# A change to a kernel

A Trainium2 kernel in Tile. Each change is traced through the code before it is run; then its result is given, and at the end why.

## The inputs

From the reference program:

~~~python
D_MODEL = 2048
BATCH = 1
SEQ = 256
DEPTH = 1
GRID_W = 64
HEAD_DIM = 128
NA_HEADS = 8
NA_WIDTH = NA_HEADS * HEAD_DIM
NA_WIN_ROWS = 8
NA_WIN_COLS = 16
DIFF_HEADS = 4
DIFF_QK_DIM = HEAD_DIM
DIFF_V_DIM = 2 * HEAD_DIM
DIFF_QK_WIDTH = DIFF_HEADS * 2 * DIFF_QK_DIM
DIFF_WIDTH = DIFF_HEADS * DIFF_V_DIM
MIX_WIDTH = NA_WIDTH + DIFF_WIDTH
IN_WIDTH = 3 * NA_WIDTH + 2 * DIFF_QK_WIDTH + DIFF_WIDTH
D_FF = -(-8 * D_MODEL // (3 * 256)) * 256
REL_BUCKETS = 32
REL_MAX_DIST = 128
Q_BLOCK = 128
LN_EPS = 1e-5
DEEPNORM_ALPHA = (2.0 * DEPTH) ** 0.25
DEEPNORM_BETA = (8.0 * DEPTH) ** -0.25
kernel_name = "hybrid_natten_diffattn_deepnorm_encoder"
_drawn_inputs = setup_inputs
def setup_inputs(seed: int = 0) -> dict:
    key = jax.random.key(seed)
    ks = jax.random.split(key, 20)
    f32 = jnp.float32
    beta = DEEPNORM_BETA
    col_scale = np.ones((IN_WIDTH,), dtype=np.float32)
    col_scale[2 * NA_WIDTH:3 * NA_WIDTH] = beta
    col_scale[IN_WIDTH - DIFF_WIDTH:] = beta
    w_in = jax.random.normal(ks[1], (DEPTH, D_MODEL, IN_WIDTH), f32) * (D_MODEL ** -0.5) * jnp.asarray(col_scale)
    return {
        'x': jax.random.normal(ks[0], (BATCH, SEQ, D_MODEL), f32),
        'ln_in_g': 1.0 + 0.02 * jax.random.normal(ks[2], (D_MODEL,), f32),
        'ln_in_b': 0.02 * jax.random.normal(ks[3], (D_MODEL,), f32),
        'w_in': w_in,
        'na_rpb': 0.1 * jax.random.normal(ks[4], (DEPTH, NA_HEADS, 2 * NA_WIN_ROWS - 1, 2 * NA_WIN_COLS - 1), f32),
        'lambda_q1': 0.1 * jax.random.normal(ks[5], (DEPTH, DIFF_QK_DIM), f32),
        'lambda_k1': 0.1 * jax.random.normal(ks[6], (DEPTH, DIFF_QK_DIM), f32),
        'lambda_q2': 0.1 * jax.random.normal(ks[7], (DEPTH, DIFF_QK_DIM), f32),
        'lambda_k2': 0.1 * jax.random.normal(ks[8], (DEPTH, DIFF_QK_DIM), f32),
        'diff_subln_g': 1.0 + 0.02 * jax.random.normal(ks[9], (DEPTH, DIFF_V_DIM), f32),
        'rel_bias_table': 0.1 * jax.random.normal(ks[10], (REL_BUCKETS, DIFF_HEADS), f32),
        'w_out': jax.random.normal(ks[11], (DEPTH, MIX_WIDTH, D_MODEL), f32) * (MIX_WIDTH ** -0.5) * beta,
        'ln1_g': 1.0 + 0.02 * jax.random.normal(ks[12], (DEPTH, D_MODEL), f32),
        'ln1_b': 0.02 * jax.random.normal(ks[13], (DEPTH, D_MODEL), f32),
        'w_gate': jax.random.normal(ks[14], (DEPTH, D_MODEL, D_FF), f32) * (D_MODEL ** -0.5) * beta,
        'w_up': jax.random.normal(ks[15], (DEPTH, D_MODEL, D_FF), f32) * (D_MODEL ** -0.5) * beta,
        'w_down': jax.random.normal(ks[16], (DEPTH, D_FF, D_MODEL), f32) * (D_FF ** -0.5) * beta,
        'ln2_g': 1.0 + 0.02 * jax.random.normal(ks[17], (DEPTH, D_MODEL), f32),
        'ln2_b': 0.02 * jax.random.normal(ks[18], (DEPTH, D_MODEL), f32),
    }
def setup_inputs(seed=0):
    import zlib
    import numpy as np
    out = dict(_drawn_inputs(seed))
    spreads = {}
    factors = {'na_rpb': 32.744,
     'lambda_k2': 7.165,
     'diff_subln_g': 22.679,
     'ln1_g': 7.96,
     'ln1_b': 7.7,
     'ln2_g': 7.858,
     'ln2_b': 8.027}
    for name, (base, spread) in spreads.items():
        noise = np.random.default_rng([zlib.crc32(name.encode()), seed]).standard_normal(out[name].shape)
        drawn = base * np.exp(spread * noise) if base else spread * noise
        out[name] = __import__('jax').numpy.asarray(drawn.astype(out[name].dtype))
    for name, factor in factors.items():
        out[name] = (out[name] * factor).astype(out[name].dtype)
    return out
~~~

## The kernel

This version passes the check below. Lines that stand in the diff are not repeated here, as marked.

~~~python
from contextlib import ExitStack
import numpy as np
import concourse.bass as bass
import concourse.tile as tile
from concourse import mybir
from concourse._compat import with_exitstack
F32 = mybir.dt.float32
F32R = mybir.dt.float32r
AF = mybir.ActivationFunctionType
ALU = mybir.AluOpType
AX = mybir.AxisListType
P = 128
S = 256
D = 2048
KT = D // P
DFF = 5632
NFC = DFF // 512
KF = DFF // P
NA_H = 8
DF_H = 4
GW = 64
ALPHA = 2.0 ** 0.25
EPS = 1e-5
# ... lines 24 to 60 stand in the diff
    tmp = ctx.enter_context(tc.tile_pool(name="tmp", bufs=2))
    slab = ctx.enter_context(tc.tile_pool(name="slab", bufs=46))
    dram = ctx.enter_context(tc.tile_pool(name="dram", bufs=1, space=bass.MemoryType.DRAM))
    ps_acc = ctx.enter_context(tc.tile_pool(name="ps_acc", bufs=6, space=bass.MemoryType.PSUM))
    ps_side = ctx.enter_context(tc.tile_pool(name="ps_side", bufs=2, space=bass.MemoryType.PSUM))
    uid = [0]
    def nm(s):
        uid[0] += 1
# ... lines 69 to 76 stand in the diff
    def load_x(t):
        for c in range(4):
            nc.sync.dma_start(chunk(h[t], c), A["x"][0, t * P : (t + 1) * P, c * 512 : (c + 1) * 512])
    def bcast_vec(ap):
        ts = [slot([P, 1024]) for _ in range(2)]
        for i in range(2):
            nc.gpsimd.dma_start(ts[i], ap[:, i * 1024 : (i + 1) * 1024].to_broadcast([P, 1024]))
        return ts
    units = []
    def add_group(name, ks, srcs, lhs):
        for i, k in enumerate(ks):
            units.append(dict(group=name, k=k, first=i == 0, last=i == len(ks) - 1, srcs=srcs, lhs=lhs))
    W_IN = A["w_in"][0]
    W_OUT = A["w_out"][0]
    W_G = A["w_gate"][0]
    W_U = A["w_up"][0]
    W_D = A["w_down"][0]
    hT, mixT, h1T, mid = {}, {}, {}, {}
    for name, off in (("dq", 3072), ("dk", 4096), ("dv", 5120), ("nq", 0), ("nk", 1024), ("nv", 2048)):
        add_group(name, range(KT), [W_IN[:, off : off + 1024]], hT)
    for n in range(2):
        add_group(("o", n), list(range(8, 16)) + list(range(8)), [W_OUT[:, n * 1024 : (n + 1) * 1024]], mixT)
    for c in range(NFC):
        add_group(("f", c), range(KT), [W_G[:, c * 512 : (c + 1) * 512], W_U[:, c * 512 : (c + 1) * 512]], h1T)
    for n in range(2):
        add_group(("d", n), range(KF), [W_D[:, n * 1024 : (n + 1) * 1024]], mid)
    U = len(units)
    raw, wh, wl = {}, {}, {}
    def load(u):
        if u >= U:
            return
        r = slot([P, 1024])
        raw[u] = r
        k, srcs = units[u]["k"], units[u]["srcs"]
        w = 1024 // len(srcs)
        for i, src in enumerate(srcs):
            nc.sync.dma_start(r[:, i * w : (i + 1) * w], src[k * P : (k + 1) * P, :])
    def split_hi(u):
        wh[u] = slot([P, 1024], F32R)
# ... lines 116 to 123 stand in the diff
            split_lo(u)
    acc = {}
# ... lines 126 to 132 stand in the diff
        xl = xl[:, t * P : (t + 1) * P]
        st, sp = un["first"], un["last"]
        hi, lo = wh[u], wl[u]
        nc.tensor.matmul(a0, xh, hi[:, :512], start=st, stop=False)
        nc.tensor.matmul(a1, xh, hi[:, 512:], start=st, stop=False)
        nc.tensor.matmul(a0, xh, lo[:, :512], start=False, stop=False)
        nc.tensor.matmul(a1, xh, lo[:, 512:], start=False, stop=False)
        nc.tensor.matmul(a0, xl, hi[:, :512], start=False, stop=sp)
        nc.tensor.matmul(a1, xl, hi[:, 512:], start=False, stop=sp)
# ... lines 142 to 159 stand in the diff
            stats[key] = small.tile([P, 4, 6], F32, tag="stats", name=nm("stats"))
        nc.vector.bn_stats(stats[key][:, c, :], src)
    def rsqrt(dst, src, mul, post=None):
        nc.gpsimd.tensor_scalar(dst, src, mul, EPS, op0=ALU.mult, op1=ALU.add)
        w = dst.shape[1]
        nc.gpsimd.tensor_tensor(dst, dst, mhalf if w == 1 else mhalf.to_broadcast([P, w]), op=ALU.pow)
        if post is not None:
            nc.gpsimd.tensor_scalar(dst, dst, post, 0.0, op0=ALU.mult, op1=ALU.add)
    def ln_end(key):
# ... lines 169 to 175 stand in the diff
        nc.vector.scalar_tensor_tensor(y, y, rstd[key], b, op0=ALU.mult, op1=ALU.add)
    def new_T(store, tiles, j):
        hi = slot([P, 4, S], F32R)
        lo = slot([P, 4, S], F32R)
        tiles[j] = (hi, lo)
        for i in range(4):
            store[4 * j + i] = (hi[:, i, :], lo[:, i, :])
    def pe_transpose4(nat):
        bk = bank()
# ... lines 185 to 191 stand in the diff
        bv = bk.rearrange("p (a b) -> p a b", b=P)
        hs, ls = hi[:, :, t * P : (t + 1) * P], lo[:, :, t * P : (t + 1) * P]
# ... lines 194 to 222 stand in the diff
    ident = const.tile([P, P], F32, name="ident")
    nc.scalar.dma_start(ident, A["c_ident"])
    load_x(0)
    load(0)
    load(1)
    load_x(1)
    for u in range(2, NPRE):
        load(u)
    mhalf = const.tile([P, 1], F32, name="mhalf")
    nc.gpsimd.memset(mhalf, -0.5)
# ... lines 233 to 240 stand in the diff
    g_in = [slot([P, 1024]) for _ in range(2)]
# ... lines 242 to 248 stand in the diff
    def spread_end(i):
        nc.scalar.copy(chunk(g_in if i < 4 else b_in, i % 4), rows.pop(i))
    ln_chunk(("in", 0), 0, chunk(h[0], 0))
    nc.vector.tensor_tensor(gbl, gbrow, gbh.bitcast(F32), op=ALU.subtract)
    for c in range(1, 4):
        ln_chunk(("in", 0), c, chunk(h[0], c))
    ln_end(("in", 0))
    for c in range(3):
        spread(c)
        spread(4 + c)
    for i in (0, 4, 1, 5, 2, 6):
# ... lines 260 to 287 stand in the diff
    nlam = const.tile([P, 1], F32, name="nlam")
    t5 = []
    def setup():
        onehot = slot([32, 512])
        nc.gpsimd.dma_start(onehot, A["c_onehot"])
        nc.gpsimd.dma_start(rel, A["rel_bias_table"])
        lv = slot([P, 4, P])
        for i, n in enumerate(("lambda_q1", "lambda_k1", "lambda_q2", "lambda_k2")):
            nc.gpsimd.dma_start(lv[:, i, :], A[n].to_broadcast([P, P]))
# ... lines 297 to 310 stand in the diff
                t5[qt],
                bass.AP(tensor=diag_d.tensor, offset=diag_d.offset + qt * P, ap=[[1, P], [512, DF_H], [1, S]]),
            )
        lp = small.tile([P, 2, P], F32, tag="lp", name="lp", bufs=1)
# ... lines 315 to 340 stand in the diff
            nc.vector.tensor_tensor_reduce(
                out=s[:, i, :],
                in0=bk[:, i * S : (i + 1) * S],
                in1=bias[i],
                scale=1.0,
                scalar=-3.0e38,
                op0=ALU.add,
                op1=ALU.max,
# ... lines 349 to 358 stand in the diff
        for kt in range(2):
            for qt in range(2):
                nc.tensor.transpose(
                    out=bk[:, kt * S + qt * P : kt * S + (qt + 1) * P],
# ... lines 363 to 370 stand in the diff
            yield None
        free[what] -= n
    def diff_head(hd):
        while have.get("dq", 0) < 4 or have.get("dk", 0) < 4 or "setup" not in have:
            yield None
# ... lines 376 to 416 stand in the diff
        rs = small.tile([P, 2], F32, tag="rs", name=nm("rs"))
# ... lines 418 to 424 stand in the diff
                nc.tensor.transpose(
                    out=bk[:, half * S + qt * P : half * S + (qt + 1) * P],
                    in_=o[:, qt, half * P : (half + 1) * P],
                    identity=ident,
                )
        j = 2 + hd // 2
        if j not in mixT_tiles:
            new_T(mixT, mixT_tiles, j)
        hi, lo = mixT_tiles[j]
        for half in range(2):
            i = 2 * (hd % 2) + half
            src = bk[:, half * S : (half + 1) * S]
            nc.scalar.activation(hi[:, i, :], src, AF.Copy, scale=subg[:, half : half + 1])
            nc.vector.scalar_tensor_tensor(
                lo[:, i, :], src, subg[:, half : half + 1], hi[:, i, :].bitcast(F32), op0=ALU.mult, op1=ALU.subtract
# ... lines 440 to 451 stand in the diff
                    offset=rpb.offset + hd * 15 * 31 + (7 - qr) * 31 - 48,
                    ap=[[1, GW], [31, 4], [1, GW]],
                ),
            )
# ... lines 456 to 465 stand in the diff
                nb[:, qt, :].rearrange("p (a b) -> p a b", b=GW)[:, :, ::-1],
                cap.rearrange("p (a b) -> p a b", b=GW),
# ... lines 468 to 500 stand in the diff
            new_T(mixT, mixT_tiles, j)
        hi, lo = mixT_tiles[j]
# ... lines 503 to 519 stand in the diff
        if name in ("dq", "dk", "nq", "nk"):
            nat = slot([P, 1024])
# ... lines 522 to 539 stand in the diff
            for i in range(2):
                y = chunk(h[t], 2 * n + i)
                nc.vector.scalar_tensor_tensor(y, y, ALPHA, a[i], op0=ALU.mult, op1=ALU.add)
                ln_chunk(("1", t), 2 * n + i, y)
            if n == 0 and t == 1:
                ln1["g"] = bcast_vec(A["ln1_g"])
# ... lines 546 to 562 stand in the diff
                ln2["g"] = bcast_vec(A["ln2_g"])
                ln2["b"] = bcast_vec(A["ln2_b"])
# ... lines 565 to 571 stand in the diff
        ln_chunk(("2", t), c, y)
# ... lines 573 to 610 stand in the diff
            f = u < NF0 or FFN <= u < FFN + NF1
            yield 0, u, f
# ... lines 613 to 623 stand in the diff
                yield 1, t1, False
                t1 += 1
    def last_steps():
        us = range(U - L2, U)
        for u in us:
            split(u)
            need(1, u)
        for i, a in enumerate(acc[1]):
            sl = slice(i * 512, i * 512 + 512)
            for u in us:
                xh, xl = (x[:, P:] for x in mid[units[u]["k"]])
                nc.tensor.matmul(a, xh, wh[u][:, sl], start=False, stop=False)
# ... lines 636 to 657 stand in the diff
def _constants():
    limits = [8, 12, 16, 23, 32, 46, 64, 91]
    onehot = np.zeros((32, 512), np.float32)
    for i in range(511):
        r = i - 255
        n = abs(r)
        b = n if n < 8 else 7 + sum(n >= x for x in limits)
        onehot[b + (16 if r > 0 else 0), 510 - i] = 1.0
    q = np.arange(128)[:, None] % GW
    k = np.arange(256)[None, :] % GW
    start = np.clip(q - 8, 0, GW - 16)
    cap = np.where((k >= start) & (k < start + 16), np.float32(3e38), np.float32(MASKED)).astype(np.float32)
    return {"c_onehot": onehot, "c_cap": cap, "c_ident": np.eye(128, dtype=np.float32)}
def kernel(**inputs):
    import concourse.bacc as _bacc
    import concourse.tile as _tile
    from concourse import mybir as _mybir
    from concourse.bass_utils import run_bass_kernel_spmd as _run
    nc = _bacc.Bacc("TRN2", target_bir_lowering=False, num_devices=1)
    arrays, args = {}, {}
    given = {name: np.ascontiguousarray(inputs[name]) for name in _INS}
    given["na_rpb"] = np.ascontiguousarray(inputs["na_rpb"][..., ::-1])
    given.update(_constants())
    for name, a in given.items():
        if a.ndim == 1:
            a = a.reshape(1, -1)
        arrays[f"in_{name}_dram"] = a
        args[name] = nc.dram_tensor(f"in_{name}_dram", a.shape, _mybir.dt.from_np(a.dtype), kind="ExternalInput").ap()
    out = nc.dram_tensor("out_0_dram", (1, S, D), F32, kind="ExternalOutput").ap()
    with _tile.TileContext(nc) as tc:
        layer_kernel(tc, args, out)
    r = _run(nc, [arrays], core_ids=[0])
    return r.results[0]["out_0_dram"]
~~~

## The check

Each version is built for the chip and then run in the instruction-level simulator with its race detector on. The run must end, and the outputs must be finite and agree with the reference within bounds. A version can fail by a data race, a semaphore race, a deadlock, NaN or inf, wrong values, a read of memory that it has not written, or a refusal by the build. The simulator fills memory that was never written with NaN and refuses most reads of bytes that still belong to an earlier tile. Tile gives a tile its slot at its first write; tiles of one tag take their slots in the order in which the code first writes them, while other ready work may be reordered; a deadlock over slots is found when the kernel is built.

## Change 1, to the kernel above

~~~diff
--- before.py
+++ after.py
@@ -24,37 +24,137 @@
 LAM_INIT = 0.8 - 0.6 * 1.0
 QSCALE = 128.0 ** -0.5
 MASKED = -1e30
+ALL = slice(None)
+SLACK = 0.2
+BACKLOG = 3.0
+SPARE = 1.5
+URGENT = 3
+class Engine:
+    def __init__(self, timed, engine, name):
+        self.timed, self.engine, self.name = timed, engine, name
+    def __getattr__(self, op):
+        def call(*args, **kw):
+            result = getattr(self.engine, op)(*args, **kw)
+            outs, ins = [], []
+            for i, (key, x) in enumerate([("", x) for x in args] + list(kw.items())):
+                if hasattr(x, "tensor") and hasattr(x, "ap"):
+                    (outs if key in ("out", "accum_out") or (i == 0 and not key) else ins).append(x)
+            self.timed.note(self.name, op, outs, ins)
+            return result
+        return call
+class Timed:
+    LATENCY = dict(pe=0.2, act=0.15, dve=0.13, pool=0.1, dma=1.2)
+    def __init__(self, nc):
+        self.nc = nc
+        self.clock = dict(pe=0.0, act=0.0, dve=0.0, pool=0.0, dma=0.7)
+        self.cells = {}
+        self.tensor = Engine(self, nc.tensor, "pe")
+        self.scalar = Engine(self, nc.scalar, "act")
+        self.vector = Engine(self, nc.vector, "dve")
+        self.gpsimd = Engine(self, nc.gpsimd, "pool")
+        self.sync = Engine(self, nc.sync, "sp")
+    def __getattr__(self, name):
+        return getattr(self.nc, name)
+    def times(self, ap):
+        name, dims = ap.tensor.name, list(ap.ap)
+        if name not in self.cells:
+            self.cells[name] = (np.zeros(64), np.zeros(64))
+        at = np.array([ap.offset % dims[0][0] if dims[0][0] > 0 else 0])
+        for step, num in dims[1:]:
+            at = np.add.outer(at, np.arange(num) * step).ravel()
+        return (*self.cells[name], np.unique(at // 64 % 64))
+    def ready(self, *aps):
+        return max([float(w[c].max()) for w, _, c in map(self.times, aps)], default=0.0)
+    def idle(self, *aps):
+        return max([float(max(w.max(), r.max())) for w, r, _ in map(self.times, aps)], default=0.0)
+    def note(self, name, op, outs, ins):
+        n = max(int(np.prod([c for _, c in list(x.ap)[1:]])) for x in outs + ins)
+        start = self.ready(*ins)
+        for w, r, c in map(self.times, outs):
+            start = max(start, float(r[c].max()), float(w[c].max()) if name != "pe" else 0.0)
+        if op == "dma_start":
+            dims = [c for _, c in list(outs[0].ap)]
+            rows = np.prod(dims[:-1])
+            end = max(self.clock["dma"], start) + float(max(rows * dims[-1] * 4 / 360e3, rows * 0.0026))
+            name = "dma"
+        else:
+            first = str(ins[0].dtype) if ins else ""
+            wide = any(bass.MemoryType.PSUM in str(getattr(x.tensor, "_space", "")) for x in ins)
+            m = int(np.prod([c for _, c in list(outs[0].ap)[1:]]))
+            if name == "pe":
+                cost = 0.107 if op == "transpose" else m / 2400 * (4 if first.endswith("float32") else 1) + 0.003
+            elif name == "act":
+                cost = 0.1 + n / 1200
+            elif name == "dve":
+                fast = op in ("tensor_scalar", "tensor_copy") and not wide
+                cost = 0.07 + n / (1920 if fast else 960)
+            else:
+                cost = 0.1 + n / 400
+            end = max(self.clock[name], start) + cost
+        self.clock[name] = end
+        for w, r, c in map(self.times, ins):
+            r[c] = np.maximum(r[c], end)
+        for w, r, c in map(self.times, outs):
+            w[c] = end + self.LATENCY[name]
+    def follows(self, tile, last):
+        self.times(tile)[1][:] = self.idle(last)
 class Side:
-    def __init__(self):
-        self.now = 0
+    def __init__(self, nc, banks):
+        self.nc, self.banks = nc, banks
         self.tasks = []
-    def add(self, gen, wait=1, first=False):
-        self.tasks.insert(0 if first else len(self.tasks), [self.now + abs(wait), wait > 0, gen])
-    def run(self):
-        self.now += 1
-        left = {True: 1, False: 2}
+    def add(self, gen, first=False):
+        task = [None, gen]
+        self.tasks.insert(0 if first else len(self.tasks), task)
+    def advance(self, task):
+        try:
+            task[0] = next(task[1])
+        except StopIteration:
+            self.tasks.remove(task)
+    def look(self):
         for task in list(self.tasks):
-            when, kind, gen = task
-            if when > self.now or not left[kind]:
-                continue
-            try:
-                wait = next(gen)
-            except StopIteration:
-                self.tasks.remove(task)
-                left[kind] -= 1
-                continue
-            if wait is not None:
-                left[kind] -= 1
-                task[0], task[1] = self.now + abs(wait), wait > 0
+            if task[0] is None:
+                self.advance(task)
+    def at(self, task):
+        engine, aps = task[0]
+        when = self.nc.ready(*aps)
+        return max(when, self.nc.idle(*self.banks[-2:-1])) if engine == "pe" else when
+    def elementwise(self, now, backlog):
+        for _ in range(4):
+            self.look()
+            done = False
+            for task in list(self.tasks):
+                if task[0] is None or task[0][0] == "pe":
+                    continue
+                clock = self.nc.clock[task[0][0]]
+                if clock < now + backlog and self.at(task) <= max(clock, now):
+                    self.advance(task)
+                    done = True
+            if not done:
+                return
+    def best(self):
+        self.look()
+        stages = [(self.at(t), i) for i, t in enumerate(self.tasks) if t[0] is not None and t[0][0] == "pe"]
+        if not stages:
+            return None, 1e9
+        now = self.nc.clock["pe"]
+        for when, i in stages:
+            if when + SLACK <= now:
+                return self.tasks[i], when
+        when, i = min(stages)
+        return self.tasks[i], when
     def drain_until(self, cond):
-        for _ in range(10000):
+        for _ in range(1000):
+            self.look()
             if cond():
                 return
-            self.run()
+            for task in list(self.tasks):
+                if task[0] is not None:
+                    self.advance(task)
+                    break
         raise RuntimeError("side work does not end")
 @with_exitstack
 def layer_kernel(ctx: ExitStack, tc: tile.TileContext, A: dict, out: bass.AP):
-    nc = tc.nc
+    nc = Timed(tc.nc)
     ctx.enter_context(tc.manual_schedule())
     const = ctx.enter_context(tc.tile_pool(name="const", bufs=1))
     small = ctx.enter_context(tc.tile_pool(name="small", bufs=4))
@@ -69,8 +169,24 @@
         return f"{s}_{uid[0]}"
     def slot(shape, dt=F32):
         return slab.tile(shape, dt, tag="slab", name=nm("sl"))
+    rings = {}
+    def ring(tag, bufs, shape=(P, 2, S), dt=F32):
+        tiles = rings.setdefault(tag, [])
+        tiles.append(tmp.tile(list(shape), dt, tag=tag, name=nm(tag), bufs=bufs))
+        if len(tiles) > bufs:
+            nc.follows(tiles[-1], tiles[-1 - bufs])
+        return tiles[-1]
+    banks, accs = [], []
     def bank():
-        return ps_side.tile([P, 512], F32, tag="side", name=nm("bk"))
+        banks.append(ps_side.tile([P, 512], F32, tag="side", name=nm("bk")))
+        if len(banks) > 2:
+            nc.follows(banks[-1], banks[-3])
+        return banks[-1]
+    def acc_bank():
+        accs.append(ps_acc.tile([P, 512], F32, tag="acc", name=nm("acc")))
+        if len(accs) > 6:
+            nc.follows(accs[-1], accs[-7])
+        return accs[-1]
     h = [[slot([P, 1024]) for _ in range(2)] for _ in range(2)]
     def chunk(ts, c):
         return ts[c // 2][:, (c % 2) * 512 : (c % 2) * 512 + 512]
@@ -116,8 +232,7 @@
         nc.scalar.activation(wh[u], raw[u], AF.Copy)
     def split_lo(u):
         wl[u] = slot([P, 1024], F32R)
-        engine = nc.gpsimd if on_pool(u) else nc.vector
-        engine.tensor_tensor(wl[u], raw[u], wh[u].bitcast(F32), op=ALU.subtract)
+        nc.vector.tensor_tensor(wl[u], raw[u], wh[u].bitcast(F32), op=ALU.subtract)
     def split(u):
         if u not in wh:
             split_hi(u)
@@ -126,7 +241,7 @@
     def mm_step(t, u):
         un = units[u]
         if un["first"]:
-            acc[t] = [ps_acc.tile([P, 512], F32, tag="acc", name=nm("acc")) for _ in range(2)]
+            acc[t] = [acc_bank() for _ in range(2)]
         a0, a1 = acc[t]
         xh, xl = un["lhs"][un["k"]]
         xh = xh[:, t * P : (t + 1) * P]
@@ -142,18 +257,21 @@
     def mm_step32(t, u, lhs):
         un = units[u]
         if un["first"]:
-            acc[t] = [ps_acc.tile([P, 512], F32, tag="acc", name=nm("acc")) for _ in range(2)]
+            acc[t] = [acc_bank() for _ in range(2)]
         for i, a in enumerate(acc[t]):
             nc.tensor.matmul(
                 a, lhs[un["k"]], raw[u][:, i * 512 : (i + 1) * 512], start=un["first"], stop=un["last"]
             )
     FFN = 8 * KT
-    POOL_PARTS = 3
     WARM = 14
-    NF0, NF1, L1, L2 = 8, 6, 5, 6
-    AHEAD, NPRE = 6, 7
-    def on_pool(u):
-        return u < NF0 + 4 and u % 2 == 0 or FFN <= u < FFN + NF1 + 6 and u % 2 == 0
+    NF0 = 8
+    NF1 = 6
+    L1 = 5
+    L2 = 6
+    R0 = 3
+    R1 = 8
+    AHEAD = 6
+    NPRE = 7
     stats, mv, rstd = {}, {}, {}
     def ln_chunk(key, c, src):
         if key not in stats:
@@ -169,7 +287,7 @@
         mv[key] = small.tile([P, 2], F32, tag="mv", name=nm("mv"))
         nc.vector.bn_aggr(mv[key], stats[key])
         rstd[key] = small.tile([P, 1], F32, tag="rstd", name=nm("rstd"))
-        rsqrt(rstd[key], mv[key][:, 1:2], 1.0)
+        nc.gpsimd.scalar_tensor_tensor(rstd[key], mv[key][:, 1:2], EPS, mhalf, op0=ALU.add, op1=ALU.pow)
     def ln_scale(key, y, g):
         nc.vector.scalar_tensor_tensor(y, y, mv[key][:, 0:1], g, op0=ALU.subtract, op1=ALU.mult)
     def ln_shift(key, y, b):
@@ -185,7 +303,7 @@
         for i in range(4):
             nc.tensor.transpose(out=bk[:, i * P : (i + 1) * P], in_=nat[:, i * P : (i + 1) * P], identity=ident)
         return bk
-    side = Side()
+    side = Side(nc, banks)
     have = {}
     hT_tiles, h1T_tiles, mid_tiles, mixT_tiles = {}, {}, {}, {}
     def evac_T(bk, hi, lo, t):
@@ -194,29 +312,45 @@
         nc.scalar.activation(hs, bv, AF.Copy)
         nc.vector.tensor_tensor(ls, bv, hs.bitcast(F32), op=ALU.subtract)
     whole = {"in": {}, "1": {}}
-    def ln_stage(key, t, c, g, b, store, tiles, n_whole):
-        if c not in tiles:
-            new_T(store, tiles, c)
-        bk = pe_transpose4(chunk(h[t], c))
-        if c < 3:
-            ln_scale((key, t), chunk(h[t], c + 1), chunk(g, c + 1))
-            ln_shift((key, t), chunk(h[t], c + 1), chunk(b, c + 1))
-        if t == 0 and 4 * c < n_whole:
-            f = tmp.tile([P, 4, P], F32, tag="nb", name=nm("f"))
-            nc.scalar.copy(f, bk.rearrange("p (a b) -> p a b", b=P))
-            hi, lo = tiles[c]
-            nc.gpsimd.tensor_copy(hi[:, :, :P], f)
-            nc.gpsimd.tensor_tensor(lo[:, :, :P], f, hi[:, :, :P].bitcast(F32), op=ALU.subtract)
-            for i in range(4):
-                whole[key][4 * c + i] = f[:, i, :]
-        else:
-            evac_T(bk, *tiles[c], t)
-        have[key, t, c] = 1
-    warm = tmp.tile([P, 512], mybir.dt.bfloat16, tag="s", name="warm", bufs=4)
+    def ln_side(key, t, g, b, store, tiles, n_whole):
+        def apply():
+            for c in range(4):
+                ln_scale((key, t), chunk(h[t], c), chunk(g, c))
+                ln_shift((key, t), chunk(h[t], c), chunk(b, c))
+                have[key, t, c, "norm"] = 1
+                yield "dve", []
+        side.add(apply(), first=True)
+        for c in range(4):
+            while (key, t, c, "norm") not in have:
+                yield None
+            yield "pe", [chunk(h[t], c)]
+            if c not in tiles:
+                new_T(store, tiles, c)
+            bk = pe_transpose4(chunk(h[t], c))
+            if t == 0 and 4 * c < n_whole:
+                f = ring("nb", 2, (P, 4, P))
+                nc.scalar.copy(f, bk.rearrange("p (a b) -> p a b", b=P))
+                for i in range(4):
+                    whole[key][4 * c + i] = f[:, i, :]
+                have[key, "whole", c] = 1
+                side.add(whole_split(key, c, f, tiles[c]))
+            else:
+                evac_T(bk, *tiles[c], t)
+                have[key, t, c] = 1
+    def whole_split(key, c, f, parts):
+        hi, lo = (x[:, :, :P] for x in parts)
+        while (key, 1, 3) not in have:
+            yield None
+        yield "act", [f]
+        nc.scalar.activation(hi, f, AF.Copy)
+        yield "dve", [hi]
+        nc.vector.tensor_tensor(lo, f, hi.bitcast(F32), op=ALU.subtract)
+        have[key, 0, c] = 1
+    warm = ring("s", 4, (P, 512), mybir.dt.bfloat16)
     nc.vector.memset(warm, 0.0)
     tiny = const.tile([P, 1], F32, name="tiny")
     nc.scalar.activation(tiny, warm[:, :1], AF.Identity)
-    gbrow = tmp.tile([P, 512], F32, tag="nb", name="gbrow")
+    gbrow = ring("nb", 2, (P, 512))
     nc.gpsimd.memset(gbrow, 0.0)
     for i, n in enumerate(("ln_in_g", "ln_in_b")):
         nc.scalar.dma_start(gbrow[i * 4 : (i + 1) * 4, :], A[n].rearrange("o (c n) -> (o c) n", n=512))
@@ -233,8 +367,9 @@
     bk = bank()
     for i in range(WARM):
         nc.tensor.matmul(bk, warm[:, :P], warm, start=True, stop=True)
-    gbh = tmp.tile([P, 512], F32R, tag="o", name="gbh")
-    gbl = tmp.tile([P, 512], F32R, tag="o", name="gbl")
+    nc.clock["pe"] *= 2
+    gbh = ring("o", 2, (P, 512), F32R)
+    gbl = ring("o", 2, (P, 512), F32R)
     nc.scalar.activation(gbh, gbrow, AF.Copy)
     pick = const.tile([P, 8], F32R, name="pick")
     nc.scalar.activation(pick, ident[:, :8], AF.Copy)
@@ -242,7 +377,7 @@
     b_in = [slot([P, 1024]) for _ in range(2)]
     rows = {}
     def spread(i):
-        rows[i] = ps_acc.tile([P, 512], F32, tag="acc", name=nm("row"))
+        rows[i] = acc_bank()
         p = pick[:, i : i + 1].to_broadcast([P, P])
         nc.tensor.matmul(rows[i], p, gbh, start=True, stop=False)
         nc.tensor.matmul(rows[i], p, gbl, start=False, stop=True)
@@ -260,28 +395,19 @@
         spread_end(i)
     spread(3)
     spread(7)
-    ln_scale(("in", 0), chunk(h[0], 0), chunk(g_in, 0))
-    ln_shift(("in", 0), chunk(h[0], 0), chunk(b_in, 0))
-    ln_stage("in", 0, 0, g_in, b_in, hT, hT_tiles, NF0)
+    side.add(ln_side("in", 0, g_in, b_in, hT, hT_tiles, NF0))
+    side.look()
     spread_end(3)
     spread_end(7)
-    ln_stage("in", 0, 1, g_in, b_in, hT, hT_tiles, NF0)
-    def ln_in_rest():
-        ln_stage("in", 0, 2, g_in, b_in, hT, hT_tiles, NF0)
-        yield 1
+    def ln_in_second():
         for i in range(4):
+            yield "dve", [chunk(h[1], i)]
             ln_chunk(("in", 1), i, chunk(h[1], i))
         ln_end(("in", 1))
-        ln_stage("in", 0, 3, g_in, b_in, hT, hT_tiles, NF0)
-        yield -1
-        ln_scale(("in", 1), chunk(h[1], 0), chunk(g_in, 0))
-        ln_shift(("in", 1), chunk(h[1], 0), chunk(b_in, 0))
-        yield 1
-        for c in range(4):
-            ln_stage("in", 1, c, g_in, b_in, hT, hT_tiles, NF0)
-            yield 1
-        side.add(setup(), 4)
-    side.add(ln_in_rest(), 1)
+        yield "dve", [mv["in", 1]]
+        yield from ln_side("in", 1, g_in, b_in, hT, hT_tiles, NF0)
+        side.add(setup())
+    side.add(ln_in_second())
     cap = const.tile([P, S], F32, name="cap")
     rel = const.tile([32, DF_H], F32, name="rel")
     subg = const.tile([P, 2], F32, name="subg")
@@ -297,14 +423,14 @@
         with nc.allow_non_contiguous_dma(reason="256 scalars"):
             nc.gpsimd.dma_start(subg, A["diff_subln_g"].rearrange("o (j p) -> p (o j)", p=P))
         nc.gpsimd.dma_start(cap, A["c_cap"])
-        yield 8
+        yield "pe", [rel, onehot]
         bk = bank()
         nc.tensor.matmul(bk[:DF_H, :], rel, onehot, start=True, stop=True)
         diag = small.tile([DF_H, 512], F32, tag="diag", name="diag", bufs=1)
         nc.vector.tensor_copy(diag, bk[:DF_H, :])
         diag_d = dram.tile([DF_H, 512], F32, name="diag_d")
         nc.gpsimd.dma_start(diag_d, diag)
-        yield -4
+        yield "dve", [diag]
         for qt in range(2):
             t5.append(slot([P, DF_H, S]))
             nc.gpsimd.dma_start(
@@ -315,26 +441,37 @@
         nc.vector.tensor_tensor(lp, lv[:, 0:4:2, :], lv[:, 1:4:2, :], op=ALU.mult)
         ls = const.tile([P, 2], F32, name="ls")
         nc.vector.reduce_sum(ls, lp, axis=AX.X)
-        yield -2
+        yield "act", [ls]
         nc.scalar.activation(ls, ls, AF.Exp)
-        yield -2
+        yield "dve", [ls]
         nc.vector.tensor_tensor(nlam, ls[:, 1:2], ls[:, 0:1], op=ALU.subtract)
         nc.vector.tensor_scalar(nlam, nlam, -LAM_INIT, None, op0=ALU.add)
         have["setup"] = 1
     qk = {}
     vt = {}
+    def split_out(dst, src):
+        hi, lo = dst
+        nc.scalar.activation(hi, src, AF.Copy)
+        nc.vector.tensor_tensor(lo, src, hi.bitcast(F32), op=ALU.subtract)
+    def mm3(out, x, y, start=True, stop=True):
+        (xh, xl), (yh, yl) = x, y
+        nc.tensor.matmul(out, xh, yh, start=start, stop=False)
+        nc.tensor.matmul(out, xh, yl, start=False, stop=False)
+        nc.tensor.matmul(out, xl, yh, start=False, stop=stop)
+    def cut(parts, *index):
+        return tuple(x[index] for x in parts)
     def qk_side(name, t, nat):
         for n in range(2):
             if (name, n) not in qk:
-                qk[name, n] = slot([P, 4, S])
-            bk = bank()
-            for i in range(4):
-                nc.tensor.transpose(out=bk[:, i * P : (i + 1) * P], in_=nat[:, n * 512 + i * P : n * 512 + (i + 1) * P], identity=ident)
-            nc.vector.tensor_copy(qk[name, n][:, :, t * P : (t + 1) * P], bk.rearrange("p (a b) -> p a b", b=P))
+                qk[name, n] = (slot([P, 4, S], F32R), slot([P, 4, S], F32R))
+            src = nat[:, n * 512 : (n + 1) * 512]
+            yield "pe", [src]
+            bk = pe_transpose4(src)
+            cols = slice(t * P, (t + 1) * P)
+            split_out(cut(qk[name, n], ALL, ALL, cols), bk.rearrange("p (a b) -> p a b", b=P))
             have[name] = have.get(name, 0) + 1
-            yield 2
     def heads(name, hm):
-        return qk[name, hm // 4][:, hm % 4, :]
+        return cut(qk[name, hm // 4], ALL, hm % 4, ALL)
     def softmax(s, bk, bias, sums):
         mx = small.tile([P, 2], F32, tag="mx", name=nm("mx"), bufs=8)
         for i in range(2):
@@ -349,10 +486,10 @@
                 accum_out=mx[:, i : i + 1],
             )
         nc.vector.tensor_scalar(mx, mx, -1.0, None, op0=ALU.mult)
-        yield -2
+        yield "act", [mx]
         for i in range(2):
             nc.scalar.activation(s[:, i, :], s[:, i, :], AF.Exp, bias=mx[:, i : i + 1], accum_out=sums[:, i : i + 1])
-        yield -2
+        yield "dve", [s, sums]
         nc.vector.reciprocal(sums, sums)
     def probs_T(blocks, dsts):
         bk = bank()
@@ -363,8 +500,8 @@
                     in_=blocks[qt][:, kt * P : (kt + 1) * P],
                     identity=ident,
                 )
-        nc.scalar.copy(dsts[0], bk[:, :S])
-        nc.vector.tensor_copy(dsts[1], bk[:, S:])
+        for kt in range(2):
+            split_out(dsts[kt], bk[:, kt * S : (kt + 1) * S])
     free = dict(s=4, o=2, nb=2)
     def take(what, n):
         while free[what] < n:
@@ -376,41 +513,40 @@
         yield from take("s", 2)
         w = []
         for qt in range(2):
+            yield "pe", [x for n in ("dq", "dk") for m in range(2) for x in heads(n, 2 * hd + m)]
             bk = bank()
             for m in range(2):
-                nc.tensor.matmul(
+                mm3(
                     bk[:, m * S : (m + 1) * S],
-                    heads("dq", 2 * hd + m)[:, qt * P : (qt + 1) * P],
+                    cut(heads("dq", 2 * hd + m), ALL, slice(qt * P, (qt + 1) * P)),
                     heads("dk", 2 * hd + m),
-                    start=True,
-                    stop=True,
                 )
-            s = tmp.tile([P, 2, S], F32, tag="s", name=nm("s"), bufs=4)
+            s = ring("s", 4)
             r = small.tile([P, 2], F32, tag="sums", name=nm("sums"), bufs=8)
             yield from softmax(s, bk, [t5[qt][:, hd, ::-1]] * 2, r)
             nc.vector.tensor_tensor(r[:, 1:2], r[:, 1:2], nlam, op=ALU.mult)
             nc.vector.tensor_scalar(s[:, 1, :], s[:, 1, :], r[:, 1:2], None, op0=ALU.mult)
             nc.vector.scalar_tensor_tensor(s[:, 0, :], s[:, 0, :], r[:, 0:1], s[:, 1, :], op0=ALU.mult, op1=ALU.add)
             w.append(s[:, 0, :])
-            yield 1 if qt == 0 else 3
+        yield "pe", w
         pt = [heads(n, 2 * hd) for n in ("dq", "dk")]
         probs_T(w, pt)
         free["s"] += 2
-        yield 3
         while "dv" not in have or have["dv"] < 2:
             yield None
         yield from take("o", 1)
+        yield "pe", [*pt[0], *pt[1], *vt["dv", 0], *vt["dv", 1]]
         bk = bank()
         for qt in range(2):
             for kt in range(2):
-                nc.tensor.matmul(
+                mm3(
                     bk[:, qt * S : (qt + 1) * S],
-                    pt[kt][:, qt * P : (qt + 1) * P],
-                    vt["dv", kt][:, hd * S : (hd + 1) * S],
+                    cut(pt[kt], ALL, slice(qt * P, (qt + 1) * P)),
+                    cut(vt["dv", kt], ALL, slice(hd * S, (hd + 1) * S)),
                     start=kt == 0,
                     stop=kt == 1,
                 )
-        o = tmp.tile([P, 2, S], F32, tag="o", name=nm("o"))
+        o = ring("o", 2)
         ms = small.tile([P, 2], F32, tag="ms", name=nm("ms"))
         for qt in range(2):
             nc.scalar.activation(o[:, qt, :], bk[:, qt * S : (qt + 1) * S], AF.Square, accum_out=ms[:, qt : qt + 1])
@@ -418,7 +554,7 @@
         rsqrt(rs, ms, 1.0 / S, 1.0 - LAM_INIT)
         for qt in range(2):
             nc.vector.tensor_scalar(o[:, qt, :], bk[:, qt * S : (qt + 1) * S], rs[:, qt : qt + 1], None, op0=ALU.mult)
-        yield 4
+        yield "pe", [o]
         bk = bank()
         for half in range(2):
             for qt in range(2):
@@ -440,12 +576,11 @@
             )
             have["mix", 8 + 2 * hd + half] = 1
         free["o"] += 1
-        yield 1
     rpb = A["na_rpb"]
     def na_bias(hd):
-        nb = tmp.tile([P, 2, S], F32, tag="nb", name=nm("nb"))
+        nb = ring("nb", 2)
         for qr in range(4):
-            nc.sync.dma_start(
+            nc.scalar.dma_start(
                 nb[(qr % 2) * GW : (qr % 2 + 1) * GW, qr // 2, :].rearrange("p (a b) -> p a b", b=GW),
                 bass.AP(
                     tensor=rpb.tensor,
@@ -456,10 +591,11 @@
         return nb
     def na_head(hd):
         yield from take("nb", 1)
+        yield "act", []
         nb = na_bias(hd)
-        yield -6
+        yield "dve", [nb]
         yield from take("s", 1)
-        s = tmp.tile([P, 2, S], F32, tag="s", name=nm("s"), bufs=4)
+        s = ring("s", 4)
         for qt in range(2):
             nc.vector.tensor_tensor(
                 s[:, qt, :].rearrange("p (a b) -> p a b", b=GW),
@@ -468,33 +604,35 @@
                 op=ALU.min,
             )
         free["nb"] += 1
-        yield 1
         while have.get("nq", 0) < 4 or have.get("nk", 0) < 4:
             yield None
+        yield "pe", [*heads("nq", hd), *heads("nk", hd)]
         bk = bank()
         for qt in range(2):
-            nc.tensor.matmul(
+            mm3(
                 bk[:, qt * S : (qt + 1) * S],
-                heads("nq", hd)[:, qt * P : (qt + 1) * P],
+                cut(heads("nq", hd), ALL, slice(qt * P, (qt + 1) * P)),
                 heads("nk", hd),
-                start=True,
-                stop=True,
             )
         r = small.tile([P, 2], F32, tag="sums", name=nm("sums"), bufs=8)
         yield from softmax(s, bk, [s[:, 0, :], s[:, 1, :]], r)
         for qt in range(2):
             nc.vector.tensor_scalar(s[:, qt, :], s[:, qt, :], r[:, qt : qt + 1], None, op0=ALU.mult)
-        yield 3
+        yield "pe", [s]
         pt = [heads(n, hd) for n in ("nq", "nk")]
         probs_T([s[:, 0, :], s[:, 1, :]], pt)
         free["s"] += 1
-        yield 3
         while have.get("nv", 0) < 2:
             yield None
+        yield "pe", [*pt[0], *pt[1], *vt["nv", 0], *vt["nv", 1]]
         bk = bank()
         for kt in range(2):
-            nc.tensor.matmul(
-                bk[:, :S], vt["nv", kt][:, hd * P : (hd + 1) * P], pt[kt], start=kt == 0, stop=kt == 1
+            mm3(
+                bk[:, :S],
+                cut(vt["nv", kt], ALL, slice(hd * P, (hd + 1) * P)),
+                pt[kt],
+                start=kt == 0,
+                stop=kt == 1,
             )
         j = hd // 4
         if j not in mixT_tiles:
@@ -503,17 +641,12 @@
         nc.scalar.activation(hi[:, hd % 4, :], bk[:, :S], AF.Copy)
         nc.vector.tensor_tensor(lo[:, hd % 4, :], bk[:, :S], hi[:, hd % 4, :].bitcast(F32), op=ALU.subtract)
         have["mix", hd] = 1
-        yield 1
     def mid_side(c, t, m):
+        yield "pe", [m]
         hi, lo = mid_tiles[c]
         evac_T(pe_transpose4(m), hi, lo, t)
         have["mid", c, t] = 1
-        yield 1
     ln1 = {}
-    def ln1_side(t):
-        for c in range(4):
-            ln_stage("1", t, c, ln1["g"], ln1["b"], h1T, h1T_tiles, NF1)
-            yield 1
     ln2 = {}
     def group_end(t, name):
         a = acc.pop(t)
@@ -522,18 +655,17 @@
             sc = QSCALE if name[1] == "q" else 1.0
             nc.scalar.activation(nat[:, :512], a[0], AF.Copy, scale=sc)
             nc.vector.tensor_scalar(nat[:, 512:], a[1], sc, None, op0=ALU.mult)
-            side.add(qk_side(name, t, nat), 2, first=True)
+            side.add(qk_side(name, t, nat), first=True)
             if t == 1 and name == "dk":
                 for hd in range(DF_H):
-                    side.add(diff_head(hd), 2 + hd)
-            if t == 1 and name == "nk":
+                    side.add(diff_head(hd))
+            if t == 1 and name == "nq":
                 for hd in range(NA_H):
-                    side.add(na_head(hd), -1 - 2 * hd)
+                    side.add(na_head(hd))
         elif name in ("dv", "nv"):
-            v = slot([P, 1024])
-            vt[name, t] = v
-            nc.scalar.copy(v[:, :512], a[0])
-            nc.vector.tensor_copy(v[:, 512:], a[1])
+            vt[name, t] = (slot([P, 1024], F32R), slot([P, 1024], F32R))
+            for i in range(2):
+                split_out(cut(vt[name, t], ALL, slice(i * 512, (i + 1) * 512)), a[i])
             have[name] = have.get(name, 0) + 1
         elif name[0] == "o":
             n = name[1]
@@ -546,17 +678,15 @@
                 ln1["b"] = bcast_vec(A["ln1_b"])
             if n == 1:
                 ln_end(("1", t))
-                ln_scale(("1", t), chunk(h[t], 0), chunk(ln1["g"], 0))
-                ln_shift(("1", t), chunk(h[t], 0), chunk(ln1["b"], 0))
-                side.add(ln1_side(t), 4, first=True)
+                side.add(ln_side("1", t, ln1["g"], ln1["b"], h1T, h1T_tiles, NF1), first=True)
         elif name[0] == "f":
             c = name[1]
             if c not in mid_tiles:
                 new_T(mid, mid_tiles, c)
-            m = tmp.tile([P, 512], F32, tag="s", name=nm("s"), bufs=4)
+            m = ring("s", 4, (P, 512))
             nc.scalar.activation(m, a[0], AF.Silu)
             nc.vector.tensor_tensor(m, m, a[1], op=ALU.mult)
-            side.add(mid_side(c, t, m), 3)
+            side.add(mid_side(c, t, m))
         else:
             n = name[1]
             if n == 0 and t == 0:
@@ -565,7 +695,7 @@
             for i in range(2):
                 ffn_end(t, 2 * n + i, a[i])
             if n == 1:
-                finish(t)
+                side.add(finish(t))
     def ffn_end(t, c, a):
         y = chunk(h[t], c)
         nc.vector.scalar_tensor_tensor(y, y, ALPHA, a, op0=ALU.mult, op1=ALU.add)
@@ -573,38 +703,23 @@
     def finish(t):
         key = ("2", t)
         ln_end(key)
-        nmr = small.tile([P, 1], F32, tag="nmr", name=nm("nmr"))
-        nc.gpsimd.tensor_tensor(nmr, mv[key][:, 0:1], rstd[key], op=ALU.mult)
-        nc.gpsimd.tensor_scalar(nmr, nmr, -1.0, None, op0=ALU.mult)
-        def parts(i):
-            sl = slice(i * 256 % 1024, i * 256 % 1024 + 256)
-            return [x[i // 4][:, sl] for x in (h[t], ln2["g"], ln2["b"])], slice(i * 256, i * 256 + 256)
-        def store(cols, y):
-            nc.sync.dma_start(out[0, t * P : (t + 1) * P, cols], y)
-        for i in range(POOL_PARTS):
-            (y, g, b), cols = parts(i)
-            nc.scalar.activation(y, y, AF.Identity, scale=rstd[key], bias=nmr)
-            nc.gpsimd.tensor_tensor(y, y, g, op=ALU.mult)
-            nc.gpsimd.tensor_tensor(y, y, b, op=ALU.add)
-        for i in range(POOL_PARTS, 8):
-            (y, g, b), cols = parts(i)
-            ln_scale(key, y, g)
-            ln_shift(key, y, b)
-            store(cols, y)
-        for i in range(POOL_PARTS):
-            (y, g, b), cols = parts(i)
-            nc.scalar.dma_start(out[0, t * P : (t + 1) * P, cols], y)
-    def need(t, u):
-        un = units[u]
-        g, k = un["group"], un["k"]
-        if g in ("dq", "dk", "dv", "nq", "nk", "nv"):
-            side.drain_until(lambda: ("in", t, k // 4) in have)
-        elif g[0] == "o":
-            side.drain_until(lambda: ("mix", k) in have)
-        elif g[0] == "f":
-            side.drain_until(lambda: ("1", t, k // 4) in have)
-        else:
-            side.drain_until(lambda: ("mid", k // 4, t) in have)
+        for c in range(4):
+            y = chunk(h[t], c)
+            ln_scale(key, y, chunk(ln2["g"], c))
+            ln_shift(key, y, chunk(ln2["b"], c))
+            nc.sync.dma_start(out[0, t * P : (t + 1) * P, c * 512 : (c + 1) * 512], y)
+            yield "dve", []
+    def wanted(t, u, whole):
+        g, k = units[u]["group"], units[u]["k"]
+        if g[0] == "o":
+            return "mix", k
+        if g[0] == "d" and isinstance(g, tuple):
+            return "mid", k // 4, t
+        return "in" if u < FFN else "1", "whole" if whole else t, k // 4
+    def possible(t, u, whole):
+        return wanted(t, u, whole) in have
+    def need(t, u, whole=False):
+        side.drain_until(lambda: possible(t, u, whole))
     def steps():
         t1 = 0
         for u in range(U):
@@ -613,11 +728,11 @@
             if f:
                 continue
             if u < FFN - 40:
-                behind = max(1, NF0 - (u - NF0) // 3)
+                behind = max(1, NF0 - (u - NF0) // R0)
             elif u < FFN:
                 behind = max(1, L1 - (FFN - 1 - u) // 3) if u < FFN - 1 else 0
             elif u < U - 30:
-                behind = max(1, NF1 - (u - FFN - NF1) // 8)
+                behind = max(1, NF1 - (u - FFN - NF1) // R1)
             else:
                 behind = max(1, L2 - (U - 1 - u) // 3) if u < U - 1 else 0
             while t1 <= u - behind and t1 < U - L2:
@@ -636,22 +751,42 @@
                 nc.tensor.matmul(a, xh, wl[u][:, sl], start=False, stop=False)
                 nc.tensor.matmul(a, xl, wh[u][:, sl], start=False, stop=u == U - 1)
             ffn_end(1, 2 + i, a)
-        finish(1)
+        for _ in finish(1):
+            pass
+    def operands(t, u, whole):
+        need(t, u, whole)
+        un = units[u]
+        if whole:
+            return [raw[u], lhs_whole(u)[un["k"]]]
+        return [wh[u], wl[u], *(x[:, t * P : (t + 1) * P] for x in un["lhs"][un["k"]])]
+    def lhs_whole(u):
+        return whole["in" if u < FFN else "1"]
     order = list(steps())
     for i, (t, u, f) in enumerate(order):
         if t == 0:
             load(u + NPRE)
-        for _, v, fv in order[i : i + AHEAD]:
-            if not fv:
+        coming = [v for _, v, fv in order[i : i + AHEAD] if not fv and v not in wh]
+        for v in coming:
+            if (0, v, False) in order[i : i + URGENT] or (1, v, False) in order[i : i + URGENT]:
                 split(v)
-        need(t, u)
+        for _ in range(8):
+            now = nc.clock["pe"]
+            side.elementwise(now, BACKLOG)
+            for v in coming:
+                if v not in wh and nc.ready(raw[v]) <= now and max(nc.clock["act"], nc.clock["dve"]) <= now + SPARE:
+                    split(v)
+            task, when = side.best()
+            main = nc.ready(*operands(t, u, f)) if possible(t, u, f) else 1e9
+            if task is None or (when + SLACK > now and when + SLACK > main):
+                break
+            side.advance(task)
+        aps = operands(t, u, f)
         if f:
-            mm_step32(t, u, whole["in" if u < FFN else "1"])
+            mm_step32(t, u, lhs_whole(u))
         else:
             mm_step(t, u)
         if units[u]["last"]:
             group_end(t, units[u]["group"])
-        side.run()
     last_steps()
 _INS = ['x', 'ln_in_g', 'ln_in_b', 'w_in', 'na_rpb', 'lambda_q1', 'lambda_k1', 'lambda_q2', 'lambda_k2',
         'diff_subln_g', 'rel_bias_table', 'w_out', 'ln1_g', 'ln1_b', 'w_gate', 'w_up', 'w_down', 'ln2_g', 'ln2_b']
~~~

### Trace

1. The hunks, in order.
 - `Engine`/`Timed` wrap `nc` and keep modelled clocks. They emit nothing extra.
 - `Side` picks side tasks by modelled time; `drain_until` forces them.
 - `ring`, `bank` and `acc_bank` create tags s (4), o (2), nb (2), side (2) and acc (6).
 - `split_lo` moves wholly to Vector; `on_pool` goes.
 - `ln_end` uses one GpSimd `scalar_tensor_tensor`.
 - `ln_side`/`whole_split` replace `ln_stage`.
 - `qk` and `vt` become hi/lo F32R pairs in slab; `mm3` does three matmuls.
 - `diff_head`, `na_head`, `mid_side` and `setup` yield engine names. The bias DMA moves to the scalar queue, and NA heads are added after nq.
 - `finish` becomes a generator; t=0 goes through `side.add(finish(t))`.
 - `wanted`/`need` and the main loop are rewritten; `last_steps` ends with `for _ in finish(1)`.

2. Does the wrapper alter arguments? `getattr(self.engine, op)(*args, **kw)` passes them unchanged, and `note` only updates the modelled clocks and NumPy arrays. A memset has no inputs, and `ready()` then defaults to 0.0. This closes.

3. Does the GpSimd rstd have written operands? `mv` comes from `bn_aggr`, and `mhalf` is memset before the first `ln_end`. The value is (var+EPS)^-0.5, as before, and all operands are SBUF. The Trainium skill does not say whether this opcode is available on GpSimd, so a small doubt remains.

4. Do the `mm3` groups share a bank safely? In scores, half m=0 runs start, middle, stop; then half m=1 opens. The skill's PSUM page says that a `first_mm` clears bits over the bank, not data, and that only an open group suffers. The first group has already ended. In the value product, qt=0 runs kt=0 and kt=1 before qt=1 starts. This closes.

5. Does overwriting head 2*hd with probabilities destroy live data? `probs_T` comes after both qt score blocks, and that head belongs to this generator alone. dv must be present before use. Hi is written by `activation`, and lo by `tensor_tensor` into F32R. This closes.

6. Can slab exceed 46 live tiles in code order? At the end of dv: h 4, hT 8, dq/dk 8, dv 4, t5 2 make 26. Weights with three units split ahead are about 8 wh/wl and 5 raw, so about 39 plus one or two nat tiles. nq adds 4 while the diff heads release 14 and mixT takes 4. The diff heads take "s" during dv, before NA heads exist, so NA tasks do not starve them. At nv: h 4, hT 8, nq/nk 8, nv 4, mixT 4 give 28 plus 13. In late FFN: mid 20, h 4, h1T 8 give 32 plus 13, which is 45. It is tight but within the limit; the exact schedule rests on the modelled clocks.

7. Does `whole_split` wait on something later? It waits for `(key, 1, 3)`. For "in", unit 16 at t=0 is the first that needs columns 0 to 7 split, and `drain_until` forces `ln_in_second`. For "1", `behind` is 0 at u=127, so t=1 of o ends before FFN units begin. f tiles take both nb slots; gbrow's last read precedes the second. This closes.

8. Is gamma chunk 3 written before `apply` reads it? `side.look()` only runs `ln_side` up to its first `yield None`; `apply` was added after the list copy. `spread_end(3)` and `spread_end(7)` follow at once. This closes.

9. Are all side tasks finished at the end? Only `look`, `elementwise`, `advance` and `drain_until` advance them. `finish(0)` is added in `group_end(0, ("d",1))`, at u=U-1. The steps near the end: u=U-2 has `behind` 6, so t1 reaches U-8. At u=U-1 `behind` is 0, but `t1 < U - L2` admits only U-7. Therefore one step follows the adding of `finish(0)`.

10. How many of its four chunks does that step emit? Let now = `clock["pe"]` = 0, the end of the last t=0 matmul. a0 is ready at about -0.216+0.2, that is 0.
 - First `scalar_tensor_tensor`, 512 elements: 0.07+0.533=0.60, ending at 0.59 or later. With latency 0.13, `bn_stats` runs 0.72 to 1.32.
 - Second pair: to 1.92, then 2.05 to 2.66.
 - In `elementwise`, `look` starts `finish`: `bn_aggr` from 2.79 ends near 2.89. `ln_scale` waits for mv at 3.02 and ends near 3.62. `ln_shift` waits for y at 3.75 and ends near 4.35. The store is emitted, then `yield "dve", []`.

11. May chunk 1 follow? The condition is `clock < now + backlog`, that is 4.35 < 3.0: false. The Vector clock can only be later if it started behind. `elementwise` returns. `best` finds no "pe" task once the mid work is done, so the loop breaks, the U-7 matmuls are emitted, and `order` is exhausted.

12. Does `last_steps` rescue it? `need(1, u)` calls `drain_until`: `look()` advances only tasks whose `task[0] is None`; `finish(0)` holds ("dve", []). The condition, ("mid", 9 or 10, 1) in `have`, is already true since group ("d",0) used the same k, so it returns. Then `for _ in finish(1)` runs only t=1. Nothing after `last_steps()` advances `side`. The old `finish(t)` was called directly and emitted every store.

13. Consequence: out[0, 0:128, 512:2048] has no store in the emitted program. Those DRAM bytes were never written; by the check's stated rule, never-written memory holds NaN, so the returned output is not finite. No instruction in the kernel reads these bytes, so a refused read does not come first.

14. Ranking. The missing stores follow from constants and a margin of 1.35 µs in the modelled clock, so they occur on every schedule. The slab total and the GpSimd opcode are only possible build failures. The forecast is that the build and run end, and that the unwritten output columns of the first 128 rows show NaN. If the output buffer were zeroed by the host, it would read as wrong values instead.

Verdict before the run: it produces NaN or inf (chance of passing: 13 in 100).

### Result

The version was refused by the build.

~~~text
ValueError: I-148: Engine Pool is invalid for TensorScalarPtr instruction. Must be DVE. A scalar_tensor_tensor runs only on the Vector engine (DVE), and the compiler refuses the program. Use nc.vector.scalar_tensor_tensor
  line 823, in kernel: layer_kernel(tc, args, out)
  line 390, in layer_kernel: ln_end(("in", 0))
  line 290, in ln_end: nc.gpsimd.scalar_tensor_tensor(rstd[key], mv[key][:, 1:2], EPS, mhalf, op0=ALU.add, op1=ALU.pow)
  line 37, in call: result = getattr(self.engine, op)(*args, **kw)
~~~

## Trying a fix

The build refuses the `scalar_tensor_tensor` in `ln_end` on Pool: that instruction, `TensorScalarPtr`, must be on DVE. Step 3 left only a doubt there. The change replaced `rsqrt(rstd[key], mv[key][:, 1:2], 1.0)` by it, and `ln_end(("in", 0))` reaches it first. No other printed GpSimd call uses this opcode. The repair must supply (var+EPS)^-0.5 from accepted operations; `rsqrt` already does so on Pool in the passing version, whereas `pow` on Vector is unproven here. Steps 9 to 12 found a second, hidden fault: `finish(0)` keeps three chunks unissued when `order` ends, as 4.35 exceeds the limit 3.0. Draining `side.tasks` before `finish(1)` issues them and keeps the generator.

~~~diff
--- before.py
+++ after.py
@@ -288,5 +288,5 @@
         nc.vector.bn_aggr(mv[key], stats[key])
         rstd[key] = small.tile([P, 1], F32, tag="rstd", name=nm("rstd"))
-        nc.gpsimd.scalar_tensor_tensor(rstd[key], mv[key][:, 1:2], EPS, mhalf, op0=ALU.add, op1=ALU.pow)
+        rsqrt(rstd[key], mv[key][:, 1:2], 1.0)
     def ln_scale(key, y, g):
         nc.vector.scalar_tensor_tensor(y, y, mv[key][:, 0:1], g, op0=ALU.subtract, op1=ALU.mult)
@@ -752,4 +752,5 @@
                 nc.tensor.matmul(a, xl, wh[u][:, sl], start=False, stop=u == U - 1)
             ffn_end(1, 2 + i, a)
+        side.drain_until(lambda: not side.tasks)
         for _ in finish(1):
             pass
~~~

`rsqrt` uses the `tensor_scalar` and `tensor_tensor` calls that the earlier kernel built on Pool, so the refusal should go. The drain makes `finish(0)` emit all four stores; no remaining task should wait on a later producer. The extra Pool instruction shifts the modelled clock slightly and can reorder side work. The main risk is the slab total, estimated at 45 of 46, and a slot deadlock that the early refusal hid. A pass is more likely than not. Chance of passing: 72 in 100.

The patched version passed the check.

The run confirms that the build accepts `rsqrt` in `ln_end` and that the patched version passes; it was not run on a chip. The patch cures the refusal and gives up the fused Pool instruction of that one line. The message names another place, `nc.vector.scalar_tensor_tensor`, which no run tried for this line. No run had `rsqrt` without the drain, so the fault of `finish(0)` is recounted but not proven; calling `finish(t)` to its end in `group_end` would also mend it.

## Why change 1 failed

The rule that decides comes from the build's message: this opcode belongs to one engine, whatever its operands. The refusal concerns the pairing of opcode and engine and is raised while `layer_kernel` is traced, before any schedule or value exists. Before the change, `rsqrt` protected these lines by splitting the arithmetic into `nc.gpsimd.tensor_scalar` and `nc.gpsimd.tensor_tensor`, which Pool takes.

On a chip. The build refuses this version, so no program exists and nothing reaches a chip.

The trace in hindsight. Step 3 went wrong. It took up the right operation but checked its operands and kept only "a small doubt" about the opcode. Step 14 then ranked it below a fault that needs a finished build. The printed code gave a strong hint: every other `scalar_tensor_tensor` shown is issued on `nc.vector`, and the passing `rsqrt` used two Pool operations for exactly this arithmetic.

The missing stores of steps 9 to 13 recount correctly from the modelled clock, but the build stopped first, and the patched version drains the tasks. The NaN outcome of step 13 was therefore never run. The slab count of step 6 did not lead to a refusal: the patched version builds and passes.

To carry over. When a change issues an opcode on an engine where the kernel has not used it, check that the engine accepts it before tracing values: here `scalar_tensor_tensor` is Vector only. Settle a doubt about legality at build first, because a refusal comes before any fault that needs a run.
